# A change to a kernel

A Trainium2 kernel in raw Bass for eight cores. Each change is traced through the code before it is run; then its result is given, and at the end why.

## The inputs

From the reference program:

~~~python
D_MODEL = 1024
BATCH = 32
SEQ = 256
DEPTH = 4
DEC_BATCH = 2
DEC_SEQ = 1024
GRID_W = 64
N_MIXERS = 2
EXPAND = 2
D_INNER = EXPAND * D_MODEL
CONV_K = 31
RET_HEADS = 4
RET_DK = D_MODEL // RET_HEADS
RET_DV = D_INNER // RET_HEADS
CHUNK = 128
ROPE_BASE = 10000.0
EPS = 1e-6
N_CONV = (DEPTH + 1) // 2
N_RET = DEPTH // 2
def setup_inputs(seed: int = 0) -> dict:
    key = jax.random.key(seed)
    ks = jax.random.split(key, 24)
    f32 = jnp.float32
    nrm = lambda k, shape, s: jax.random.normal(k, shape, f32) * s
    base_decay = np.log(-np.log(1.0 - 2.0 ** (-5.0 - np.arange(RET_HEADS)))).astype(np.float32)
    return {
        "x_prompt": nrm(ks[0], (BATCH, SEQ, D_MODEL), 1.0),
        "x_sample": nrm(ks[1], (DEC_BATCH, DEC_SEQ, D_MODEL), 1.0),
        "c": nrm(ks[2], (DEC_BATCH, D_MODEL), 1.0),
        "state_ret": nrm(ks[3], (DEC_BATCH, N_RET, 2, RET_HEADS, RET_DK, RET_DV), 0.5),
        "c_ctx": nrm(ks[4], (D_MODEL,), 1.0),
        "ada_w": nrm(ks[5], (DEPTH, D_MODEL, 3 * D_MODEL), D_MODEL ** -0.5),
        "ada_b": nrm(ks[6], (DEPTH, 3 * D_MODEL), 0.01),
        "norm_g": 1.0 + nrm(ks[7], (DEPTH, D_MODEL), 0.01),
        "final_norm_g": 1.0 + nrm(ks[8], (D_MODEL,), 0.01),
        "conv_w_in": nrm(ks[9], (N_CONV, D_MODEL, 3 * D_INNER), D_MODEL ** -0.5),
        "conv_dw": nrm(ks[10], (N_CONV, CONV_K, D_INNER), CONV_K ** -0.5),
        "conv_dw_b": nrm(ks[11], (N_CONV, D_INNER), 0.01),
        "conv_ln_g": 1.0 + nrm(ks[12], (N_CONV, D_INNER), 0.01),
        "conv_ln_b": nrm(ks[13], (N_CONV, D_INNER), 0.01),
        "conv_w_out": nrm(ks[14], (N_CONV, D_INNER, D_MODEL), D_INNER ** -0.5),
        "ret_w_in": nrm(ks[15], (N_RET, D_MODEL, 2 * D_MODEL + 2 * D_INNER), D_MODEL ** -0.5),
        "ret_log_decay": jnp.asarray(base_decay)[None, None, :] + nrm(ks[16], (N_RET, 2, RET_HEADS), 0.1),
        "ret_gn_g": 1.0 + nrm(ks[17], (N_RET, D_INNER), 0.01),
        "ret_w_out": nrm(ks[18], (N_RET, D_INNER, D_MODEL), D_INNER ** -0.5),
    }
~~~

## The kernel

This version passes the check below. Parts that the changes do not touch are left out, as marked.

~~~python
import numpy as np
from contextlib import ExitStack
import concourse.bass as bass
import concourse.mybir as mybir
from concourse.bass_utils import run_bass_kernel_spmd
F32 = mybir.dt.float32
BF16 = mybir.dt.bfloat16
AF = mybir.ActivationFunctionType
ALU = mybir.AluOpType
D = 1024
DI = 2048
T = 1280
SEG = 256
NSEG = 5
KW = 31
NPH = 4
# ... lines 17 to 19 left out
SEGM = 64
H = 4
NL = 4
EPS = 1e-6
BLKS = [(0, 512), (512, 512), (1024, 256)]
BI = range(3)
UPW = NSEG * SEGW
YW = NSEG * SEGM
# ... lines 28 to 35 left out
    def mark(self, key):
        self.n += self.step
        self.table[key] = self.n
        return self.sem, self.step
# ... lines 40 to 45 left out
    def wait_ge(self, count, key):
        v = count.at(key)
        if v > self.passed.get(count.name, 0):
            self.passed[count.name] = v
            self.e.wait_ge(count.sem, v)
class Banks:
    def __init__(self):
        self.where = {}
# ... lines 54 to 59 left out
        return self.put(key, min(ring, key=lambda b: (self.age.get(b, 0), b)))
# ... lines 61 to 63 left out
        before = self.holder.get(bank)
        self.holder[bank] = key
        self.where[key] = bank
        return bank, before
class Draft:
    def wait_ge(self, sem, v):
        return self
    def then_inc(self, sem, v):
        return self
    def matmul(self, *a, **k):
        return self
# ... lines 75 to 144 left out
def build_program():
# ... lines 146 to 150 left out
    prm_d = din("prm", [128, NPRM])
# ... lines 152 to 154 left out
    cdw_d = din("cdw", [2, 128, 64 * NTAP * NPH])
# ... lines 156 to 163 left out
    with ExitStack() as es:
        def sb(name, shape, dt):
            return es.enter_context(nc.sbuf_tensor(name, shape, dt))
        XT = sb("XT", [128, 8, T], F32)
        HT = sb("HT", [128, 8, T], BF16)
        PRM = sb("PRM", [128, NPRM], F32)
        CONDT = sb("CONDT", [128, 16], F32)
        SCT = sb("SCT", [128, 8, 2], BF16)
# ... lines 172 to 178 stand in the diff
        WB = [sb(f"WB{i}", [128, 4096], BF16) for i in range(2)]
        ADA = [sb(f"ADA{i}", [128, 8, 128], BF16) for i in range(2)]
        RSB = sb("RSB", [128, 512], F32)
        TF = [sb(f"TF{i}", [128, 512], F32) for i in range(4)]
        TB = [sb(f"TB{i}", [128, 512], BF16) for i in range(4)]
        FST = [sb(f"FST{i}", [128, 2, 512], F32) for i in range(2)]
        SMALL = sb("SMALL", [128, 64], F32)
        LG = sb("LG", [128, 24], F32)
        EPSC = sb("EPSC", [128, 1], F32)
        COLS = sb("COLS", [128, 4, 8], F32)
        ARF = sb("ARF", [128, 3584], F32)
        AR = sb("AR", [128, 38016], BF16)
        ps = [es.enter_context(nc.psum_tensor(f"ps{i}", [128, 512], F32)) for i in range(8)]
        psb = [ps[i][:].bitcast(BF16) for i in range(8)]
        PSTAT = 5
        PSTATS = (5, 4, 5)
        CONV = (0, 1, 2, 3, 4, 6, 7)
        TAIL = (0, 1, 2, 3, 6, 7)
        STEPS = [(ft, bi) for bi in BI for ft in range(8)]
        ALL = tuple(range(8))
# ... lines 199 to 208 left out
        UPF = [WB[i][:, 0:2880].rearrange("p (c f w) -> p c f w", c=2, f=NPH) for i in range(2)]
# ... lines 210 to 213 left out
        TAPS = ARF[:, 0:64 * NTAP * NPH]
# ... lines 215 to 217 left out
        V = [AR[:, i * 5120:(i + 1) * 5120].rearrange("p (t v) -> p t v", t=10) for i in range(2)]
        R1 = AR[:, 10240:15360].rearrange("p (r t) -> p r t", r=4)
        KS = AR[:, 15360:20480].rearrange("p (t w k) -> p t w k", t=10, w=2)
        ST = [AR[:, 20480 + i * 4096:24576 + i * 4096].rearrange("p (r d v) -> p r d v", r=4, d=2) for i in range(2)]
        QS = AR[:, 28672:32768].rearrange("p (r w d t) -> p r w d t", r=4, w=2, d=2)
        SG = AR[:, 32768:37888].rearrange("p (t v) -> p t v", t=10)
        PT = [x.rearrange("p (j i) -> p j i", j=2) for x in (TB[0][:], TB[1][:], TB[2][:], TB[3][:], RSB[:].bitcast(BF16)[:, 0:512])]
        COS = ARF[:, 0:1024]
        SIN = ARF[:, 1024:2048]
        DT = ARF[:, 2048:2560]
        WQ = ARF[:].bitcast(BF16)[:, 5120:5632].rearrange("p (w i) -> p w i", w=2)
        E1 = ARF[:, 2816:2944]
        E2 = ARF[:, 2944:3072]
        DIJ = ARF[:, 3072:3200]
        FS = [FST[0], FST[1]]
# ... lines 233 to 238 stand in the diff
            o, ww = POFF[name]
            return PRM[:, o + a:o + a + (ww - a if w is None else w)]
        isS = prm("isS")
        def x_done(l, kt, bi):
            return ("free", ("o", l, kt, bi) if l % 2 == 0 else ("o", l, H - 1, kt, bi))
        def rsb(l, bi):
            t0, n = BLKS[bi]
# ... lines 246 to 250 left out
        def conv_out(ct, bi):
            a, w = 128 * bi, BLKS[bi][1] // 4
            return C[:, ct, :, a:a + w]
        def by_phase(tile, bi):
            return tile[:, :BLKS[bi][1]].rearrange("p (f t) -> p f t", f=NPH)
        def chunks_of(rows):
            return rows.rearrange("p t (f m) -> p f t m", f=NPH)
        pe_done = Count(nc, "pe_done")
        act_done = Count(nc, "act_done")
        dve_done = Count(nc, "dve_done")
        pool_done = Count(nc, "pool_done")
# ... lines 262 to 275 left out
        c_in = [Count(nc, f"c_in{k}", 16) for k in range(2)]
# ... lines 277 to 279 left out
        y_out = [Count(nc, f"y_out{k}", 16) for k in range(4)]
        counts = [pe_done, act_done, dve_done, pool_done, prm_in, cond_in, *wo_in, wo3_in, *wx_in, *wg_in, *cwo_in, rope_in, taps_in, *u4_in, *c_in,
                  *x_in, *ada0_in, *wa_in, *wb_in, *ada_in, *ext_in, *st_out[0], *st_out[1], *y_out]
        banks = Banks()
        def ada_slot(l, ot):
            return ot % 4
# ... lines 286 to 295 stand in the diff
            return wx_in[ct - 2] if l == 0 and ct in (2, 3) else wa_in[ct % 2]
        def mods_after(pr, k):
            return 0 if pr == 0 and k < 3 else 2 if k == 3 and 1 <= pr <= 5 else 1
        GATES = [(ct, bi) for ct in range(12) for bi in BI] + [(ct, bi) for bi in BI for ct in range(12, 16)]
        def gate_weights(ct):
            return WA[ct // 2 % 2][:, ct % 2]
        def todo_of(l):
            return [(l, ot) for ot in range(16, 24) if l % 2 == 0] + [(l + 1, ot) for ot in range(24 if l % 2 == 0 else 16) if l < 3]
        def tensor_program(e):
            q = Stream(e)
            todo = []
            def claim(key, at=None, ring=None):
                bank, before = banks.take_of(key, ring) if at is None else banks.put(key, at)
                for c in (act_done, dve_done):
                    if ("free", before) in c.table:
                        q.wait_ge(c, ("free", before))
                return ps[bank]
            def mod_group(l, ot):
                pm = claim(("mod", l, ot), ring=ALL if l == 2 and ot < 16 else CONV if l or ot >= 16 else TAIL)
# ... lines 315 to 325 left out
            def mod_drain(k):
                for _ in range(min(k, len(todo))):
                    mod_group(*todo.pop(0))
            def rms_sum(l, kt, bi):
                n = BLKS[bi][1]
                pst = claim(("ms", l, bi), at=PSTATS[bi]) if kt == 0 else ps[PSTATS[bi]]
                q.wait_ge(pool_done, "ones")
                q.wait_ge(act_done, ("sq", l, bi, kt))
                e.matmul(pst[:, :n], lhsT=ONESD[:], rhs=TB[kt % 4][:, :n], start=(kt == 0), stop=(kt == 7)).then_inc(*pe_done.mark(("sqmm", l, bi, kt)))
# ... lines 335 to 337 left out
            def conv_ab(l, ct, bi):
                t0, n = BLKS[bi]
                for w_, name in ((0, "a"), (1, "b")):
                    pa = claim((name, l, ct, bi), ring=CONV)
                    q.wait_ge(ab_in(l, ct), ("ab", l, ct))
                    q.wait_ge(act_done, ("ht", l, bi, 7))
# ... lines 344 to 358 left out
            def tail(l, out, last_zt=None):
                for i, (ft, bi) in enumerate(STEPS):
                    out(ft, bi)
                    if i >= 3:
                        rms_sum(l + 1, *STEPS[i - 3])
                    if i == 4 and last_zt is not None:
                        last_zt()
                for kt, bi in STEPS[-3:]:
                    rms_sum(l + 1, kt, bi)
            def conv_layer(l):
# ... lines 369 to 372 left out
                for pr in range(8):
                    if pr + 1 < 8:
                        for k in range(2):
                            for bi in BI:
                                conv_ab(l, 2 * pr + 2 + k, bi)
                            mod_drain(mods_after(pr, k))
# ... lines 379 to 403 stand in the diff
                q.wait_ge(cwo_in[ft], l)
                q.wait_ge(dve_done, ("z", l, 12, bi))
                for c in range(15):
                    if c > 12:
                        q.wait_ge(dve_done, ("z", l, c, bi))
                    e.matmul(by_phase(po, bi), lhsT=wv[:, c, :], rhs=conv_out(c, bi), start=(c == 0), stop=False)
                q.wait_ge(dve_done, ("z", l, 15, bi))
                e.matmul(by_phase(po, bi), lhsT=wv[:, 15, :], rhs=conv_out(15, bi), start=False, stop=True).then_inc(*pe_done.mark(("o", l, ft, bi)))
            def ret_qk(l, h, which, bi):
                t0, n = BLKS[bi]
                for x in range(2):
                    pq = claim(("qk", l, h, which, bi, x), ring=ALL if h else CONV)
                    q.wait_ge(act_done, ("ht", l, bi, 7))
# ... lines 417 to 421 left out
            def ret_vg(l, h, which, t):
                pv = claim(("vg", l, h, which, t), ring=ALL if (h, which) != (0, 0) else CONV)
                q.wait_ge(act_done, ("ht", l, t // 4, 7))
# ... lines 425 to 428 left out
                e.matmul(pv[:], lhsT=HT[:, 7, t * 128:(t + 1) * 128], rhs=wv[:, 7, :], start=False, stop=True).then_inc(*pe_done.mark(("vg", l, h, which, t)))
# ... lines 430 to 453 left out
            def ret_kv(l, h, d, r):
                for dkt in range(2):
                    pp = claim(("kv", l, h, d, r, dkt), ring=ALL)
                    q.wait_ge(act_done, ("ks", l, h, r))
                    q.wait_ge(act_done, ("free", ("vg", l, h, 0, 2 * r + 1)))
                    e.matmul(pp[:], lhsT=KS[:, 2 * r, d, dkt * 128:(dkt + 1) * 128], rhs=V[h % 2][:, 2 * r, :], start=True, stop=False)
                    e.matmul(pp[:], lhsT=KS[:, 2 * r + 1, d, dkt * 128:(dkt + 1) * 128], rhs=V[h % 2][:, 2 * r + 1, :], start=False, stop=True).then_inc(*pe_done.mark(("kv", l, h, d, r, dkt)))
            def ret_o(l, h, r):
                for c in range(2):
# ... lines 463 to 466 left out
                    last = e.matmul(po[:], lhsT=PT[r][:, 1, c * 128:(c + 1) * 128], rhs=V[h % 2][:, 2 * r, :], start=False, stop=(r == 4))
                    if r < 4:
                        q.wait_ge(dve_done, ("qs", l, h, r))
                        for d in range(2):
                            q.wait_ge(act_done, ("st", l, h, d, r))
                            for dkt in range(2):
                                last = e.matmul(po[:], lhsT=QS[:, r, d, dkt, c * 128:(c + 1) * 128], rhs=ST[d][:, r, dkt, :], start=False, stop=(d == 1 and dkt == 1))
                    last.then_inc(*pe_done.mark(("ro", l, h, t)))
# ... lines 475 to 483 left out
            def ret_out(l, h, ft, bi):
# ... lines 485 to 488 left out
                if h < 3:
                    q.wait_ge(wo_in[ft // 2 % 2], (l, h, ft // 2))
# ... lines 491 to 496 left out
                e.matmul(pov, lhsT=w[:, 3], rhs=chunks_of(V[h % 2][:, ta:tb, 384:512]), start=False, stop=True).then_inc(*pe_done.mark(("o", l, h, ft, bi)))
            def ret_layer(l):
# ... lines 499 to 503 left out
                for h in range(H):
                    ret_kt(l, h, 0)
                    ret_kt(l, h, 3)
                    for s in range(NSEG):
# ... lines 508 to 520 left out
                        if h == H - 1:
                            mod_drain(2)
                    for r in range(NSEG):
# ... lines 524 to 535 left out
                        if h == H - 1:
                            mod_drain(1)
                mod_drain(1)
# ... lines 539 to 551 left out
        def scalar_program(e):
            q = Stream(e)
            def rms_square(l, kt, bi):
# ... lines 555 to 567 left out
                e.activation(out=TB[kt % 4][:, :n], in_=XT[:, kt, t0:t0 + n], func=AF.Square).then_inc(*act_done.mark(("sq", l, bi, kt)))
            def rms_rs(l, bi):
                n = BLKS[bi][1]
                q.wait_ge(pe_done, ("sqmm", l, bi, 7))
                q.wait_ge(pool_done, "ones")
# ... lines 573 to 575 left out
                e.activation(out=rs, in_=ps[PSTATS[bi]][:, :n], func=AF.Ln, bias=EPSC[:], scale=1.0).then_inc(*act_done.mark(("free", ("ms", l, bi))))
                q.wait_ge(act_done, ("free", ("ms", l, bi)))
                e.activation(out=rs, in_=rs, func=AF.Exp, scale=-0.5).then_inc(*act_done.mark(("rs", l, bi)))
            def rms_ht(l, kt, bi):
# ... lines 580 to 582 left out
                if l % 2 == 0:
                    to, of = HT[:, kt, t0:t0 + n], TF[kt % 4][:, :n]
                else:
                    to = chunks_of(HT[:, kt, t0:t0 + n].rearrange("p (t i) -> p t i", i=128))
                    of = TF[kt % 4][:, :n].rearrange("p (f t m) -> p f t m", t=n // 128, m=32)
                e.activation(out=to, in_=of, func=AF.Identity, bias=sh, scale=1.0).then_inc(*act_done.mark(("ht", l, bi, kt)))
# ... lines 589 to 592 left out
            def conv_sigmoid(l, ct, bi):
                n = BLKS[bi][1]
                i = AB.index((ct, bi))
# ... lines 596 to 599 left out
                if i >= 2:
                    q.wait_ge(dve_done, ("free", ("a", l) + AB[i - 2]))
                e.activation(out=SIG[i % 2][:, :n], in_=ps[banks.where[("b", l, ct, bi)]][:, :n], func=AF.Sigmoid).then_inc(*act_done.mark(("free", ("b", l, ct, bi))))
            def conv_evict(l, j, ct):
                c, sl = ct % 2, ct // 2 % 2
                for g in range(4):
                    q.wait_ge(pe_done, ("y", l, ct, g))
# ... lines 607 to 620 stand in the diff
                    if i == 1 and last_z is not None:
                        last_z()
                    if i == 11:
                        rms_rs(l + 1, 0)
                    if i >= 12 and l + 1 < NL:
                        rms_ht(l + 1, *STEPS[i - 12])
                    if i == 19:
                        rms_rs(l + 1, 1)
                if l + 1 < NL:
                    for kt in range(4, 8):
                        rms_ht(l + 1, kt, 1)
                rms_rs(l + 1, 2)
                if l + 1 < NL:
                    for kt in range(8):
                        rms_ht(l + 1, kt, 2)
            def conv_layer(l, j):
# ... lines 637 to 644 left out
                        for kt in range(8):
                            rms_ht(l, kt, 2)
                for pr in range(8):
                    if pr + 1 < 8:
                        for ct in (2 * pr + 2, 2 * pr + 3):
                            for bi in BI:
# ... lines 651 to 658 stand in the diff
                    e.activation(out=m2[:, :n], in_=m2[:, :n], func=AF.Ln).then_inc(*act_done.mark(("cln", l, bi)))
                    q.wait_ge(act_done, ("cln", l, bi))
                    e.activation(out=RS[:, BLKS[bi][0]:BLKS[bi][0] + n], in_=m2[:, :n], func=AF.Exp, scale=-0.5).then_inc(*act_done.mark(("crs", l, bi)))
                for i, (ct, bi) in enumerate(GATES):
                    t0, n = BLKS[bi]
                    q.wait_ge(pe_done, ("g", l, ct, bi))
                    if i >= 2:
                        q.wait_ge(dve_done, ("z", l) + GATES[i - 2])
                    e.activation(out=TB[2 * (i % 2)][:, :n], in_=ps[banks.where[("g", l, ct, bi)]][:, :n], func=AF.Silu).then_inc(*act_done.mark(("free", ("g", l, ct, bi))))
                    q.wait_ge(dve_done, ("t1", l, ct, bi))
                    e.activation(out=TB[2 * (i % 2) + 1][:, :n], in_=TF[i % 4][:, :n], func=AF.Silu, scale=prm("lng", j * 16 + ct, 1), bias=prm("lnb", j * 16 + ct, 1)).then_inc(*act_done.mark(("yb", l, ct, bi)))
                ret_columns(l + 1, j)
                ret_decays(l + 1, 0)
                tail(l)
            def ret_columns(l, j):
                q.wait_ge(prm_in, "prm")
                e.activation(out=LG[:, 0:8], in_=prm("ld", j * 8, 8), func=AF.Exp).then_inc(*act_done.mark(("lg0", l)))
                q.wait_ge(dve_done, ("lg", l))
                for h in range(H):
                    lgf, lgb = LG[:, h:h + 1], LG[:, 4 + h:5 + h]
                    e.activation(out=COLS[:, h, 0:1], in_=prm("c127mp"), func=AF.Exp, scale=lgf)
                    e.activation(out=COLS[:, h, 1:2], in_=prm("c255mp"), func=AF.Exp, scale=lgf)
                    e.activation(out=COLS[:, h, 2:3], in_=prm("cp"), func=AF.Exp, scale=lgb)
                    e.activation(out=COLS[:, h, 3:4], in_=prm("c128pp"), func=AF.Exp, scale=lgb)
                    e.activation(out=COLS[:, h, 4:5], in_=lgf, func=AF.Exp, scale=256.0)
                    e.activation(out=COLS[:, h, 5:6], in_=lgb, func=AF.Exp, scale=256.0).then_inc(*act_done.mark(("cols", l, h)))
            def ret_decays(l, h):
# ... lines 686 to 692 left out
                e.activation(out=E2, in_=prm("dneg"), func=AF.Exp, scale=lgb).then_inc(*act_done.mark(("e2", l, h)))
# ... lines 694 to 698 left out
                e.activation(out=WQ[:, 1, 128:256], in_=prm("row128mi"), func=AF.Exp, scale=lgb).then_inc(*act_done.mark(("decays", l, h)))
            def ret_r1(l, h, which):
                t0, n = BLKS[2]
                for x in range(2):
                    q.wait_ge(pe_done, ("qk", l, h, which, 2, x))
                    e.activation(out=R1[:, which * 2 + x, t0:t0 + n], in_=ps[banks.where[("qk", l, h, which, 2, x)]][:, :n], func=AF.Copy,
                                 scale=0.0625 if which else 1.0).then_inc(*act_done.mark(("free", ("qk", l, h, which, 2, x))))
                act_done.table[("r1", l, h, which, 2)] = act_done.n
            def ret_v(l, h, t):
# ... lines 708 to 710 left out
                e.activation(out=V[h % 2][:, t, :], in_=ps[banks.where[("vg", l, h, 0, t)]][:], func=AF.Copy).then_inc(*act_done.mark(("free", ("vg", l, h, 0, t))))
            def ret_gate(l, h, t):
# ... lines 713 to 715 left out
                e.activation(out=SG[:, t, :], in_=ps[banks.where[("vg", l, h, 1, t)]][:], func=AF.Silu).then_inc(*act_done.mark(("free", ("vg", l, h, 1, t))))
            def ret_ks(l, h, r):
# ... lines 718 to 725 left out
                e.activation(out=KS[:, 2 * r + 1, 1, :], in_=pb[:, 256:512], func=AF.Identity, scale=COLS[:, h, 3:4]).then_inc(*act_done.mark(("free", ("kt", l, h, r))))
                act_done.table[("ks", l, h, r)] = act_done.n
            def ret_state(l, h, d, r):
# ... lines 729 to 734 left out
                e.activation(out=ST[d][:, r], in_=FS[d][:], func=AF.Identity, scale=isS).then_inc(*act_done.mark(("st", l, h, d, r)))
            def ret_last_state(l, h):
                for d in range(2):
                    q.wait_ge(dve_done, ("s", l, h, d, 0 if d else 3))
                    for dkt in range(2):
# ... lines 740 to 742 left out
                        e.activation(out=FS[d][:, dkt, :], in_=ps[banks.where[k]][:], func=AF.Copy).then_inc(*act_done.mark(("free", k)))
                    act_done.table[("s", l, h, d, 4)] = act_done.n
            def ret_sqrt(l, h, r):
# ... lines 746 to 748 left out
                e.activation(out=SMALL[:, b0 + 16:b0 + 18], in_=mv[:, :, 1], func=AF.Sqrt, bias=EPSC[:], scale=1.0).then_inc(*act_done.mark(("sd", l, h, r)))
# ... lines 750 to 813 left out
        def vector_program(e):
            q = Stream(e)
            todo = []
            def pbank(key):
                return ps[banks.where[key]]
            def mod_add(l, ot):
                q.wait_ge(pe_done, ("mod", l, ot))
                e.tensor_tensor(out=MODS[l][:, ot, :], in0=pbank(("mod", l, ot))[:, 0:2], in1=prm("adab", l * 24 + ot, 1).broadcast_to([128, 2]), op=ALU.add).then_inc(*dve_done.mark(("free", ("mod", l, ot))))
                if l > 0 and ot == (23 if l % 2 else 15):
                    q.wait_ge(dve_done, ("free", ("mod", l, ot)))
                    e.tensor_scalar(out=GMS[l][:], in0=MODS[l][:, 8:16, :], scalar1=1.0, scalar2=None, op0=ALU.add).then_inc(*dve_done.mark(("gm1", l)))
                    q.wait_ge(dve_done, ("gm1", l))
                    e.tensor_tensor(out=GMS[l][:], in0=GMS[l][:], in1=prm("ng", l * 8, 8).unsqueeze(2).broadcast_to([128, 8, 2]), op=ALU.mult).then_inc(*dve_done.mark(("gm", l)))
            def first_scale(kt):
                q.wait_ge(dve_done, ("free", ("mod", 0, 8 + kt)))
                e.scalar_tensor_tensor(out=GMS[0][:, kt, :], in0=MODS[0][:, 8 + kt, :], scalar=1.0, in1=prm("ng", kt, 1).broadcast_to([128, 2]), op0=ALU.add, op1=ALU.mult).then_inc(*dve_done.mark(("gm", 0, kt)))
            def mod_drain(k):
                for _ in range(min(k, len(todo))):
                    mod_add(*todo.pop(0))
            def rms_scale(l, kt, bi):
# ... lines 834 to 842 left out
                if l < NL:
                    q.wait_ge(dve_done, ("gm", l) if l else ("gm", l, kt))
                    if bi > 0 or kt >= 4:
                        q.wait_ge(act_done, ("ht", l, bi, kt - 4) if kt >= 4 else ("ht", l, bi - 1, kt + 4))
                elif bi > 0 or kt >= 4:
                    q.wait_ge(y_out[kt % 4], (bi, kt - 4) if kt >= 4 else (bi - 1, kt + 4))
                e.scalar_tensor_tensor(out=TF[kt % 4][:, :n], in0=XT[:, kt, t0:t0 + n], scalar=g, in1=rsb(l, bi), op0=ALU.mult, op1=ALU.mult).then_inc(*dve_done.mark(("xn", l, bi, kt)))
            def conv_band(l, ct, g):
# ... lines 851 to 855 left out
                e.tensor_tensor(out=DGM[ct % 2][:, g].rearrange("p j (f c) -> p (j f) c", c=32), in0=ID32[:].unsqueeze(1).broadcast_to([128, 36, 32]),
                                in1=w.unsqueeze(2).broadcast_to([128, 36, 32]), op=ALU.mult).then_inc(*dve_done.mark(("dg", l, ct, g)))
            def conv_u(l, ct, bi):
                n = BLKS[bi][1]
                c, sl = ct % 2, ct // 2 % 2
                i = AB.index((ct, bi))
                q.wait_ge(pe_done, ("a", l, ct, bi))
                q.wait_ge(act_done, ("free", ("b", l, ct, bi)))
                if ct >= 4:
                    q.wait_ge(u4_in[sl], ("u4", l, ct // 2 - 2))
                to = UP[sl][:, c, :, segments(bi), LPAD:LPAD + SEGM]
                a = pbank(("a", l, ct, bi))[:, :n].rearrange("p (f s m) -> p f s m", f=NPH, m=SEGM)
                b = SIG[i % 2][:, :n].rearrange("p (f s m) -> p f s m", f=NPH, m=SEGM)
                e.tensor_tensor(out=to, in0=a, in1=b, op=ALU.mult).then_inc(*dve_done.mark(("free", ("a", l, ct, bi))))
            def conv_pads(l, ct):
                u = UP[ct // 2 % 2][:, ct % 2]
# ... lines 872 to 894 stand in the diff
                e.tensor_scalar(out=m2[:, :n], in0=m2[:, :n], scalar1=0.0, scalar2=EPS, op0=ALU.max, op1=ALU.add).then_inc(*dve_done.mark(("cvar", l, bi)))
# ... lines 896 to 901 stand in the diff
                i = GATES.index((ct, bi))
                q.wait_ge(act_done, ("yb", l, ct, bi))
                e.tensor_tensor(out=conv_out(ct, bi), in0=by_phase(TB[2 * (i % 2) + 1], bi), in1=by_phase(TB[2 * (i % 2)], bi), op=ALU.mult).then_inc(*dve_done.mark(("z", l, ct, bi)))
            def out_add(l, key, ft, bi):
                t0, n = BLKS[bi]
                q.wait_ge(pe_done, key)
                e.scalar_tensor_tensor(out=XT[:, ft, t0:t0 + n], in0=pbank(key)[:, :n], scalar=MODS[l][:, 16 + ft, cond_of(bi):cond_of(bi) + 1], in1=XT[:, ft, t0:t0 + n], op0=ALU.mult, op1=ALU.add).then_inc(*dve_done.mark(("free", key)))
            def tail(l, add):
                for i, (ft, bi) in enumerate(STEPS):
                    add(ft, bi)
                    if i >= 12:
                        rms_scale(l + 1, *STEPS[i - 12])
                for kt, bi in STEPS[12:]:
                    rms_scale(l + 1, kt, bi)
            def conv_layer(l, j):
                if l > 0:
                    q.wait_ge(pe_done, ("zt", l - 1, H - 1, 4))
                q.wait_ge(pool_done, ("up0", l))
# ... lines 920 to 929 left out
                for pr in range(7):
                    for k in range(2):
                        ct = 2 * pr + 2 + k
                        for bi in BI:
                            conv_u(l, ct, bi)
                        conv_pads(l, ct)
# ... lines 936 to 946 stand in the diff
                conv_var(l, 2)
                conv_shift(l, 1)
                conv_shift(l, 2)
                for i, (ct, bi) in enumerate(GATES):
                    t0, n = BLKS[bi]
                    if i >= 4:
                        q.wait_ge(act_done, ("yb", l) + GATES[i - 4])
                    q.wait_ge(dve_done, ("nmr", l, 2))
                    e.tensor_tensor(out=by_phase(TF[i % 4], bi), in0=conv_out(ct, bi), in1=by_phase(RS[:, t0:t0 + n], bi), op=ALU.mult).then_inc(*dve_done.mark(("t0", l, ct, bi)))
                    q.wait_ge(dve_done, ("t0", l, ct, bi))
                    e.tensor_tensor(out=TF[i % 4][:, :n], in0=TF[i % 4][:, :n], in1=NMR[:, t0:t0 + n], op=ALU.add).then_inc(*dve_done.mark(("t1", l, ct, bi)))
                    if i >= 1:
                        conv_z(l, *GATES[i - 1])
# ... lines 960 to 963 left out
                tail(l, lambda ft, bi: out_add(l, ("o", l, ft, bi), ft, bi))
            def ret_columns(l):
                q.wait_ge(act_done, ("lg0", l))
                e.tensor_scalar(out=LG[:, 16:24], in0=LG[:, 0:8], scalar1=1.0, scalar2=None, op0=ALU.mult).then_inc(*dve_done.mark(("lg2", l)))
                q.wait_ge(dve_done, ("lg2", l))
                e.tensor_scalar(out=LG[:, 0:8], in0=LG[:, 16:24], scalar1=-1.0, scalar2=None, op0=ALU.mult)
                e.tensor_scalar(out=LG[:, 8:16], in0=LG[:, 16:24], scalar1=-128.0, scalar2=None, op0=ALU.mult)
                e.tensor_tensor(out=DIJ, in0=prm("dpos"), in1=prm("dneg"), op=ALU.subtract).then_inc(*dve_done.mark(("lg", l)))
                for h in range(H):
                    q.wait_ge(act_done, ("cols", l, h))
                    e.tensor_scalar(out=COLS[:, h, 4:6], in0=COLS[:, h, 4:6], scalar1=isS, scalar2=None, op0=ALU.mult).then_inc(*dve_done.mark(("colsS", l, h)))
            def ret_decays(l, h):
                q.wait_ge(act_done, ("e2", l, h))
                e.tensor_tensor(out=E1, in0=E1, in1=prm("mge"), op=ALU.mult)
                e.tensor_tensor(out=E2, in0=E2, in1=prm("mle"), op=ALU.mult).then_inc(*dve_done.mark(("m2", l, h)))
# ... lines 979 to 982 left out
                e.tensor_tensor(out=DT[:, 256:384], in0=E1, in1=E2, op=ALU.add).then_inc(*dve_done.mark(("dt", l, h)))
            def ret_rope(l, h, which, bi):
# ... lines 985 to 993 left out
                else:
                    q.wait_ge(act_done, ("ht", l, 2, 7))
                for y, (a, b) in enumerate(((k1, k2), (k2, k1))):
                    e.scalar_tensor_tensor(out=TF[0][:, :n], in0=pbank(a)[:, :n], scalar=ks, in1=COS[:, t0:t0 + n], op0=ALU.mult, op1=ALU.mult).then_inc(*dve_done.mark((m, y, 0)))
                    e.scalar_tensor_tensor(out=TF[1][:, :n], in0=pbank(b)[:, :n], scalar=ks, in1=SIN[:, t0:t0 + n], op0=ALU.mult, op1=ALU.mult).then_inc(*dve_done.mark((m, y, 1)))
                    q.wait_ge(dve_done, (m, y, 1))
                    e.tensor_tensor(out=R1[:, which * 2 + y, t0:t0 + n], in0=TF[0][:, :n], in1=TF[1][:, :n], op=ALU.add if y else ALU.subtract).then_inc(*dve_done.mark((m, y, 2)))
# ... lines 1001 to 1003 left out
            def ret_pt(l, h, r):
# ... lines 1005 to 1011 left out
                e.tensor_tensor(out=PT[r].rearrange("p j i -> p (j i)"), in0=pbank(("sc", l, h, r))[:], in1=DT, op=ALU.mult).then_inc(*dve_done.mark(("pt", l, h, r)))
                dve_done.table[("free", ("sc", l, h, r))] = dve_done.n
            def ret_qs(l, h, r):
# ... lines 1015 to 1020 left out
                e.tensor_tensor(out=QS[:, r, 1], in0=qv, in1=WQ[:, 1].unsqueeze(1).broadcast_to([128, 2, 256]), op=ALU.mult).then_inc(*dve_done.mark(("qs", l, h, r)))
            def ret_state(l, h, d, r):
# ... lines 1023 to 1026 left out
                for dkt in range(2):
                    k = ("kv", l, h, d, r, dkt)
                    q.wait_ge(pe_done, k)
                    if not first:
                        q.wait_ge(st_out[d][dkt], (l, h, before))
                        q.wait_ge(dve_done, ("free", ("kv", l, h, d, before, dkt)))
                    e.scalar_tensor_tensor(out=FS[d][:, dkt, :], in0=FS[d][:, dkt, :], scalar=COLS[:, h, 4 + d:5 + d], in1=pbank(k)[:], op0=ALU.mult, op1=ALU.add).then_inc(*dve_done.mark(("free", k)))
                dve_done.table[("s", l, h, d, r)] = dve_done.n
            def ret_norm(l, h, r):
# ... lines 1036 to 1039 left out
                for c in range(2):
                    q.wait_ge(pe_done, ("ro", l, h, 2 * r + c))
                    e.bn_stats(out=st6[c], in_=pbank(("ro", l, h, 2 * r + c))[:]).then_inc(*dve_done.mark(("bs6", l, h, r, c)))
# ... lines 1043 to 1045 left out
                for c in range(2):
# ... lines 1047 to 1051 left out
                    q.wait_ge(act_done, ("free", ("vg", l, h, 1, t)))
                    q.wait_ge(dve_done, ("mv", l, h, r))
                    e.scalar_tensor_tensor(out=TF[2 + c][:], in0=pbank(("ro", l, h, t))[:], scalar=mv[c][:, 0:1], in1=SG[:, t, :], op0=ALU.subtract, op1=ALU.mult).then_inc(*dve_done.mark(("free", ("ro", l, h, t))))
                q.wait_ge(act_done, ("sd", l, h, r))
                e.reciprocal(out=sd, in_=sd).then_inc(*dve_done.mark(("rsd", l, h, r)))
            def ret_layer(l):
# ... lines 1058 to 1060 left out
                for h in range(H):
                    for s in range(NSEG):
                        if s > 0 and h in (1, 2):
                            for ft in (2 * s - 2, 2 * s - 1):
                                for bi in BI:
                                    out_add(l, ("o", l, h - 1, ft, bi), ft, bi)
# ... lines 1067 to 1071 left out
                        if h == H - 1:
                            mod_drain(2)
                    for r in range(NSEG):
# ... lines 1075 to 1078 left out
                            for which, bi in QKS[r]:
                                if bi < 2:
                                    ret_rope(l, h + 1, which, bi)
                        else:
                            for ft in OUTS[r]:
                                for bi in BI:
                                    out_add(l, ("o", l, h - 1, ft, bi), ft, bi)
# ... lines 1086 to 1091 stand in the diff
            for kt in range(8):
                mod_add(0, 8 + kt)
                first_scale(kt)
                mod_add(0, kt)
                rms_scale(0, kt, 0)
            for l in range(NL):
                todo.extend(todo_of(l))
# ... lines 1099 to 1102 left out
        def gpsimd_program(e):
# ... lines 1104 to 1121 left out
            def mod_drain(k):
                for _ in range(min(k, len(todo))):
                    mod_load(*todo.pop(0))
# ... lines 1125 to 1136 left out
            def conv_layer(l, j):
# ... lines 1138 to 1147 left out
                e.memset(WB[1][:, 0:2880], 0.0).then_inc(*pool_done.mark(("up0", l)))
                if l > 0:
                    mod_drain(4)
                    conv_wab(l, j, 2)
                    conv_wab(l, j, 3)
                for pr in range(8):
                    for k in range(2):
                        if pr < 6:
                            conv_wab(l, j, 2 * pr + 4 + k)
                        if pr < 7:
                            mod_drain(mods_after(pr, k))
                    if (l, pr) == (0, 0):
                        mod_drain(4)
                    for k in range(2):
                        mod_drain(mods_after(pr, 2 + k))
# ... lines 1163 to 1166 left out
            def conv_wo(l, j, ft):
                q.wait_ge(pe_done, ("y", l, 15, 3))
                if ft == 7:
                    q.wait_ge(c_in[0], ("c", l, 6))
                e.dma_start(out=CWO[ft], in_=cwout_d[j, ft], max_dma_last_dim=4096).then_inc(*cwo_in[ft].mark(l))
# ... lines 1172 to 1194 left out
            def ret_layer(l, j):
# ... lines 1196 to 1209 left out
                mod_drain(14)
                for c in (2, 3):
                    ret_wo(l, j, 2, c)
                    mod_drain(1)
                q.wait_ge(pe_done, ("sc", l, 3, 4))
                q.wait_ge(dve_done, ("qs", l, 3, 2))
# ... lines 1216 to 1223 stand in the diff
            for l in range(NL):
                todo.extend(todo_of(l))
                if l % 2 == 0:
                    conv_layer(l, l // 2)
                else:
                    ret_layer(l, l // 2)
        def sync_program(e):
# ... lines 1231 to 1236 left out
            def conv_layer(l, j):
# ... lines 1238 to 1242 left out
                for pr in range(9):
                    sl = pr % 2
                    if pr < 8:
                        for ct in (2 * pr, 2 * pr + 1):
                            q.wait_ge(dve_done, ("pads", l, ct))
                            q.wait_ge(dve_done, ("free", ("a", l, ct, 2)))
                        if pr >= 2:
                            q.wait_ge(pe_done, ("y", l, 2 * pr - 3, 3))
                        for g in range(4):
                            for f in range(NPH):
                                e.dma_start(out=U4F[sl][32 * f:32 * f + 32, :, g, :], in_=UPF[sl][32 * g:32 * g + 32, :, f, :]).then_inc(*u4_in[sl].mark(("u4", l, pr)))
# ... lines 1254 to 1260 stand in the diff
                q.wait_ge(dve_done, ("t1", l - 1, 15, 2))
                q.wait_ge(pe_done, ("g", l - 1, 0, 0))
                e.dma_start(out=ARF[:, 0:2048], in_=rope_d.rearrange("p a t -> p (a t)")).then_inc(*rope_in.mark(l))
                for h in range(H):
                    for d in (1, 0):
                        if h > 0:
                            for dkt in range(2):
                                q.wait_ge(st_out[d][dkt], (l, h - 1, 4))
                        e.dma_start(out=FST[d][:], in_=ext_d[j, d, h].rearrange("(t p) v -> p t v", p=128)).then_inc(*ext_in[d].mark((l, h)))
# ... lines 1270 to 1272 left out
            e.dma_start(out=PRM[:], in_=prm_d[:]).then_inc(*prm_in.mark("prm"))
            e.dma_start(out=CONDT[:], in_=cond_d[:]).then_inc(*cond_in.mark("cond"))
            for bi, (t0, n) in enumerate(BLKS):
# ... lines 1276 to 1283 left out
            for bi, (t0, n) in enumerate(BLKS):
                for kt in range(8):
                    q.wait_ge(dve_done, ("xn", NL, bi, kt))
                    e.dma_start(out=yT_v[:, kt, t0:t0 + n], in_=TF[kt % 4][:, :n]).then_inc(*y_out[kt % 4].mark((bi, kt)))
# ... lines 1288 to 1372 left out
~~~

## The check

Each version is built for the chip and then run in the instruction-level simulator with its race detector on. The run must end, and the outputs must be finite and agree with the reference within bounds. A version can fail by a data race, a semaphore race, a deadlock, NaN or inf, wrong values, a read of memory that it has not written, or a refusal by the build. The simulator fills memory that was never written with NaN and refuses most reads of bytes that still belong to an earlier tile. The race detector takes semaphore waits and drains, with what follows from them, as order. Queue order serves between TensorE's matmuls and transposes, except in the row-tile case below; on another engine it does not order a compute instruction's write after an earlier compute instruction's read, whatever the distance. It also counts as data races, when nothing orders them, two engines on one PSUM bank and 32-partition quadrant, reads included; two matmuls from different row tiles of one tiling mode into one bank and quadrant; and two Pool instructions in which different Q7 cores both read or both write the same 16 partitions, the cores being counted from each operand's start partition. A wait on an engine's compute instruction covers its earlier compute instructions. Most reads of SBUF or PSUM bytes last written under another tensor's name are refused, padding included.

## Change 1, to the kernel above

~~~diff
--- before.py
+++ after.py
@@ -172,7 +172,7 @@
         IDB = sb("IDB", [128, 128], BF16)
         ID32 = sb("ID32", [128, 32], BF16)
         ONESD = sb("ONESD", [128, 128], BF16)
-        ONESI = sb("ONESI", [128, 128], BF16)
+        ONESI = sb("ONESI", [128, 4, 128], BF16)
         MODS = [sb(f"MOD{i}", [128, 24, 2], F32) for i in range(NL)]
         GMS = [sb(f"GM{i}", [128, 8, 2], F32) for i in range(NL)]
         WA = [sb(f"WA{i}", [128, 2, 8, 128], BF16) for i in range(2)]
@@ -233,6 +233,7 @@
         WO3 = AR[:, 10240:14336].rearrange("p (c n) -> p c n", c=4)
         CADA = [ADA[0][:], ADA[1][:]] + [FST[i][:].rearrange("p d v -> p (d v)").bitcast(BF16)[:, k * 1024:(k + 1) * 1024].rearrange("p (k m) -> p k m", k=8) for i in range(1) for k in range(2)]
         WADA = [WB[0][:, k * 1024:(k + 1) * 1024].rearrange("p (k m) -> p k m", k=8) for k in range(4)]
+        PARTS = [FST[1][:].rearrange("p d v -> p (d v)").bitcast(BF16)[:, i * 320:(i + 1) * 320] for i in range(4)]
         SIG = [FST[1][:, i, :] for i in range(2)]
         WO = [ADA[i][:].rearrange("p k m -> p (k m)").rearrange("p (c n) -> p c n", c=4) for i in range(2)]
         def prm(name, a=0, w=None):
@@ -286,10 +287,7 @@
         def ada_tile(l, ot):
             return (WADA if l == 2 and ot < 16 else CADA)[ada_slot(l, ot)]
         PAIR0 = [(ct, bi) for bi in BI for ct in range(2)]
-        SUMS = [(bi, ct) for cts in (range(12), range(12, 16)) for bi in BI for ct in cts]
         AB = PAIR0 + [(ct, bi) for ct in range(2, 16) for bi in BI]
-        def sq_done(l, i):
-            return (dve_done if i % 2 else act_done), ("csq", l) + SUMS[i]
         def ab_weights(l, ct, w):
             return CADA[2 * (ct - 2) + w] if l == 0 and ct in (2, 3) else WA[ct % 2][:, w]
         def ab_in(l, ct):
@@ -379,25 +377,29 @@
                     for k in range(2):
                         conv_dw(l, 2 * pr + k)
                         mod_drain(mods_after(pr, 2 + k))
-                for bi in BI:
-                    claim(("mean", l, bi), ring=CONV)
-                    claim(("c2", l, bi), ring=CONV)
-                for i, (bi, ct) in enumerate(SUMS):
-                    n = BLKS[bi][1]
-                    p1, p2 = ps[banks.where[("mean", l, bi)]], ps[banks.where[("c2", l, bi)]]
-                    for k in range(2):
-                        q.wait_ge(c_in[k], ("c", l, (4 if ct < 12 else 6) + k))
-                    e.matmul(by_phase(p1, bi), lhsT=ONESI[:], rhs=conv_out(ct, bi), start=(ct == 0), stop=(ct == 15)).then_inc(*pe_done.mark(("meanmm", l, bi, ct)))
-                    q.wait_ge(*sq_done(l, i))
-                    e.matmul(p2[:, :n], lhsT=ONESI[:], rhs=TB[i % 4][:, :n], start=(ct == 0), stop=(ct == 15)).then_inc(*pe_done.mark(("csqmm", l, i)))
-                for ct, bi in GATES:
+                conv_gates(l, GATES[:3])
+                conv_sums(l)
+                conv_gates(l, GATES[3:])
+                tail(l, lambda ft, bi: conv_o(l, ft, bi))
+            def conv_gates(l, tiles):
+                for ct, bi in tiles:
                     t0, n = BLKS[bi]
                     pg = claim(("g", l, ct, bi), ring=CONV)
                     q.wait_ge(wg_in[ct % 4], ("g", l, ct))
                     for kt in range(7):
                         e.matmul(pg[:, :n], lhsT=gate_weights(ct)[:, kt, :], rhs=HT[:, kt, t0:t0 + n], start=(kt == 0), stop=False)
                     e.matmul(pg[:, :n], lhsT=gate_weights(ct)[:, 7, :], rhs=HT[:, 7, t0:t0 + n], start=False, stop=True).then_inc(*pe_done.mark(("g", l, ct, bi)))
-                tail(l, lambda ft, bi: conv_o(l, ft, bi))
+            def conv_sums(l):
+                for bi, (t0, n) in enumerate(BLKS):
+                    w = n // 4
+                    for x, name in enumerate(("mean", "c2")):
+                        pv = claim((name, l, bi), ring=ALL)
+                        q.wait_ge(dve_done, "onesi")
+                        q.wait_ge(dve_done, ("low", l, x))
+                        for f in range(NPH):
+                            e.matmul(pv[:, f * w:(f + 1) * w], lhsT=ONESI[:, f], rhs=PARTS[2 * x][:, 128 * bi:128 * bi + w], start=True, stop=False)
+                            last = e.matmul(pv[:, f * w:(f + 1) * w], lhsT=ONESI[:, f], rhs=PARTS[2 * x + 1][:, 128 * bi:128 * bi + w], start=False, stop=True)
+                        last.then_inc(*pe_done.mark((name, l, bi)))
             def conv_o(l, ft, bi):
                 wv = CWO[ft].rearrange("p (c m) -> p c m", c=16)
                 po = claim(("o", l, ft, bi), ring=TAIL)
@@ -607,14 +609,11 @@
                     if ct >= 4:
                         q.wait_ge(c_in[sl], ("c", l, ct // 2 - 2))
                     e.activation(out=Y4[sl][:, c, g, :], in_=ps[banks.where[("y", l, ct, g)]][:, :YW], func=AF.Identity,
+                                 bias=prm("dwb", j * 64 + ct * 4 + g, 1), scale=1.0).then_inc(*act_done.mark(("y4", l, ct, g)))
+                    if ct > 0:
+                        q.wait_ge(dve_done, ("sumsq", l, ct - 1, g))
+                    e.activation(out=TB[g][:, :YW], in_=ps[banks.where[("y", l, ct, g)]][:, :YW], func=AF.Square,
                                  bias=prm("dwb", j * 64 + ct * 4 + g, 1), scale=1.0).then_inc(*act_done.mark(("free", ("y", l, ct, g))))
-            def conv_square(l, i):
-                bi, ct = SUMS[i]
-                for k in range(2):
-                    q.wait_ge(c_in[k], ("c", l, (4 if ct < 12 else 6) + k))
-                if i >= 4:
-                    q.wait_ge(pe_done, ("csqmm", l, i - 4))
-                e.activation(out=by_phase(TB[i % 4], bi), in_=conv_out(ct, bi), func=AF.Square).then_inc(*act_done.mark(("csq", l, bi, ct)))
             def tail(l, last_z=None):
                 for i, (kt, bi) in enumerate(STEPS):
                     rms_square(l + 1, kt, bi)
@@ -651,8 +650,6 @@
                                 conv_sigmoid(l, ct, bi)
                     for ct in (2 * pr, 2 * pr + 1):
                         conv_evict(l, j, ct)
-                for i in range(0, 48, 2):
-                    conv_square(l, i)
                 for bi, (t0, n) in enumerate(BLKS):
                     q.wait_ge(dve_done, ("cvar", l, bi))
                     m2 = TF[2 * (bi % 2) + 1]
@@ -872,23 +869,47 @@
                 q.wait_ge(dve_done, ("free", ("a", l, ct, 1)))
                 e.tensor_scalar(out=u[:, :, 1:4, 0:LPAD], in0=u[:, :, 0:3, SEGM:SEGM + LPAD], scalar1=isS, scalar2=None, op0=ALU.mult)
                 e.tensor_scalar(out=u[:, :, 0:3, SEGM + LPAD:SEGW], in0=u[:, :, 1:4, LPAD:2 * LPAD], scalar1=isS, scalar2=None, op0=ALU.mult).then_inc(*dve_done.mark(("pads", l, ct)))
-            def conv_square(l, i):
-                bi, ct = SUMS[i]
-                for k in range(2):
-                    q.wait_ge(c_in[k], ("c", l, (4 if ct < 12 else 6) + k))
-                if i >= 4:
-                    q.wait_ge(pe_done, ("csqmm", l, i - 4))
-                e.tensor_tensor(out=by_phase(TB[i % 4], bi), in0=conv_out(ct, bi), in1=conv_out(ct, bi), op=ALU.mult).then_inc(*dve_done.mark(("csq", l, bi, ct)))
+            def conv_total(l, j, ct, g):
+                acc = TF[g % 2][:, :YW]
+                y = pbank(("y", l, ct, g))[:, :YW]
+                bias = prm("dwb", j * 64 + ct * 4 + g, 1)
+                q.wait_ge(pe_done, ("y", l, ct, g))
+                if ct == 0 and g < 2:
+                    q.wait_ge(act_done, ("ht", l, 2, 7))
+                    e.tensor_scalar(out=acc, in0=y, scalar1=bias, scalar2=None, op0=ALU.add).then_inc(*dve_done.mark(("free", ("y", l, ct, g))))
+                else:
+                    q.wait_ge(dve_done, ("free", ("y", l, ct, g - 2) if g > 1 else ("y", l, ct - 1, g + 2)))
+                    e.scalar_tensor_tensor(out=acc, in0=y, scalar=bias, in1=acc, op0=ALU.add, op1=ALU.add).then_inc(*dve_done.mark(("free", ("y", l, ct, g))))
+            def conv_total_sq(l, ct, g):
+                acc = TF[2 + g % 2][:, :YW]
+                q.wait_ge(act_done, ("free", ("y", l, ct, g)))
+                if ct == 0 and g < 2:
+                    e.tensor_copy(out=acc, in_=TB[g][:, :YW]).then_inc(*dve_done.mark(("sumsq", l, ct, g)))
+                else:
+                    q.wait_ge(dve_done, ("sumsq", l, ct, g - 2) if g > 1 else ("sumsq", l, ct - 1, g + 2))
+                    e.tensor_tensor(out=acc, in0=TB[g][:, :YW], in1=acc, op=ALU.add).then_inc(*dve_done.mark(("sumsq", l, ct, g)))
+            def conv_halves(l):
+                for x, key in enumerate(("y", "sumsq")):
+                    a, b = TF[2 * x][:, :YW], TF[2 * x + 1][:, :YW]
+                    hi, lo = PARTS[2 * x], PARTS[2 * x + 1]
+                    q.wait_ge(dve_done, ("sumsq", l, 15, 3))
+                    q.wait_ge(dve_done, ("free", ("a", l, 15, 2)))
+                    e.tensor_tensor(out=a, in0=a, in1=b, op=ALU.add).then_inc(*dve_done.mark(("total", l, x)))
+                    q.wait_ge(dve_done, ("total", l, x))
+                    e.tensor_copy(out=hi, in_=a).then_inc(*dve_done.mark(("high", l, x)))
+                    q.wait_ge(dve_done, ("high", l, x))
+                    e.tensor_tensor(out=lo, in0=a, in1=hi, op=ALU.subtract).then_inc(*dve_done.mark(("low", l, x)))
             def conv_var(l, bi):
                 t0, n = BLKS[bi]
                 mu, m2 = TF[2 * (bi % 2)], TF[2 * (bi % 2) + 1]
-                q.wait_ge(pe_done, ("meanmm", l, bi, 15))
+                q.wait_ge(pe_done, ("mean", l, bi))
+                q.wait_ge(dve_done, ("low", l, 1))
                 if bi == 2:
                     q.wait_ge(dve_done, ("nmr", l, 0))
                 e.tensor_copy(out=mu[:, :n], in_=pbank(("mean", l, bi))[:, :n]).then_inc(*dve_done.mark(("free", ("mean", l, bi))))
                 q.wait_ge(dve_done, ("free", ("mean", l, bi)))
                 e.tensor_tensor(out=m2[:, :n], in0=mu[:, :n], in1=mu[:, :n], op=ALU.mult).then_inc(*dve_done.mark(("mu2", l, bi)))
-                q.wait_ge(pe_done, ("csqmm", l, SUMS.index((bi, 15))))
+                q.wait_ge(pe_done, ("c2", l, bi))
                 q.wait_ge(dve_done, ("mu2", l, bi))
                 e.tensor_tensor(out=m2[:, :n], in0=pbank(("c2", l, bi))[:, :n], in1=m2[:, :n], op=ALU.subtract).then_inc(*dve_done.mark(("free", ("c2", l, bi))))
                 q.wait_ge(dve_done, ("free", ("c2", l, bi)))
@@ -896,6 +917,9 @@
             def conv_shift(l, bi):
                 t0, n = BLKS[bi]
                 q.wait_ge(act_done, ("crs", l, bi))
+                if bi == 2:
+                    for k in range(2):
+                        q.wait_ge(c_in[k], ("c", l, 6 + k))
                 e.scalar_tensor_tensor(out=NMR[:, t0:t0 + n], in0=TF[2 * (bi % 2)][:, :n], scalar=-1.0, in1=RS[:, t0:t0 + n], op0=ALU.mult, op1=ALU.mult).then_inc(*dve_done.mark(("nmr", l, bi)))
             def conv_z(l, ct, bi):
                 t0, n = BLKS[bi]
@@ -936,11 +960,16 @@
                         mod_drain(mods_after(pr, k))
                     for k in range(2):
                         for g in range(4):
+                            conv_total(l, j, 2 * pr + k, g)
                             conv_band(l, 2 * pr + 2 + k, g)
+                            conv_total_sq(l, 2 * pr + k, g)
                         mod_drain(mods_after(pr, 2 + k))
-                mod_drain(2)
-                for i in range(1, 48, 2):
-                    conv_square(l, i)
+                for ct in (14, 15):
+                    for g in range(4):
+                        conv_total(l, j, ct, g)
+                        conv_total_sq(l, ct, g)
+                    mod_drain(1)
+                conv_halves(l)
                 conv_var(l, 0)
                 conv_var(l, 1)
                 conv_shift(l, 0)
@@ -1086,6 +1115,11 @@
                             mod_drain(1)
                 mod_drain(1)
                 tail(l, lambda ft, bi: out_add(l, ("o", l, H - 1, ft, bi), ft, bi))
+            e.memset(ONESI[:], 0.0).then_inc(*dve_done.mark("zeros"))
+            q.wait_ge(dve_done, "zeros")
+            for f in range(3):
+                e.memset(ONESI[32 * f:32 * f + 32, f], 1.0 / DI)
+            e.memset(ONESI[96:128, 3], 1.0 / DI).then_inc(*dve_done.mark("onesi"))
             q.wait_ge(prm_in, "prm")
             e.tensor_copy(out=IDB[:], in_=prm("ident")).then_inc(*dve_done.mark("idb"))
             e.tensor_copy(out=ID32[:], in_=prm("id32")).then_inc(*dve_done.mark("id32"))
@@ -1216,8 +1250,7 @@
                 e.dma_start(out=WO3.rearrange("p c n -> p (c n)"), in_=rwout_d[j, 3], max_dma_last_dim=4096).then_inc(*wo3_in.mark(l))
                 mod_drain(6)
             e.memset(ONESD[:], 1.0 / D)
-            e.memset(EPSC[:], EPS)
-            e.memset(ONESI[:], 1.0 / DI).then_inc(*pool_done.mark("ones"))
+            e.memset(EPSC[:], EPS).then_inc(*pool_done.mark("ones"))
             for k in range(4):
                 for o in (8 + 2 * k, 2 * k):
                     e.dma_start(out=ADA0[:, o:o + 2], in_=adaw_d[0, o:o + 2].rearrange("o p x -> p o x")).then_inc(*ada0_in[k].mark("w"))
@@ -1254,7 +1287,7 @@
                     if pr >= 1:
                         c0, s0 = 2 * pr - 2, (pr - 1) % 2
                         for g in range(4):
-                            q.wait_ge(act_done, ("free", ("y", l, c0 + 1, g)))
+                            q.wait_ge(act_done, ("y4", l, c0 + 1, g))
                             for f in range(NPH):
                                 e.dma_start(out=C[32 * g:32 * g + 32, c0:c0 + 2, f, :], in_=Y4[s0][32 * f:32 * f + 32, :, g, :]).then_inc(*c_in[s0].mark(("c", l, pr - 1)))
             def ret_layer(l, j):
~~~

### Trace

1. Hunks, in order.
- ONESI grows from [128,128] to [128,4,128] BF16.
- PARTS is added: four 320-column BF16 views of FST[1], which also holds SIG.
- SUMS and `sq_done` go.
- Tensor: per-tile mean and square matmuls become `conv_gates(l, GATES[:3])`, `conv_sums` (six banks, ring ALL), then the remaining gates.
- Scalar: `conv_evict` reads each y bank twice, Identity to Y4 (mark "y4") and Square to TB[g] (mark "free"). `conv_square` goes.
- Vector: `conv_total` reads the y bank into TF[0..1], `conv_total_sq` adds TB[g] into TF[2..3], and `conv_halves` writes PARTS. `conv_var` and `conv_shift` waits change. The DVE loop is interleaved.
- ONESI memsets move from Pool to DVE.
- Sync: the wait before the C stores becomes "y4".

2. Does ONESI have a complete writer before its reader? DVE zeroes it, waits on "zeros", writes 1/DI at partitions 32f of plane f for f = 0, 1, 2 and 3, and marks "onesi" on the last. `conv_sums` waits `("onesi")`, and a wait on a compute instruction covers the engine's earlier compute instructions. The start partitions are 0, 32, 64 and 96. Pool still marks "ones" after ONESD and EPSC. Closed.

3. Is PARTS safe on top of SIG and FST[1]? It spans 4 x 320 BF16 = 2560 of FST[1]'s 4096 bytes per partition, so all of SIG[0] and part of SIG[1]. `conv_halves` waits on `("free", ("a", l, 15, 2))`, the last SIG reader. The ACT writes of SIG precede those reads through the wait on "free" of b. The next layer's FST[1] load waits on dve "t1" of (15,2), which follows `conv_var(l, 2)` and so pe "c2" of bi 2, the last PARTS matmul. Closed.

4. Are the `conv_sums` shapes right? YW = 5 x 64 = 320. For bi 0, w = 128 at column 0; for bi 1, 128 at column 128; for bi 2, 64 at column 256, ending at 320. The outputs f*w fill 512, 512 and 256 columns. Each f is a finished start/stop pair before the next start. The Trainium skill's PSUM page says `first_mm` clears bits over the bank and not data, so earlier columns keep their sums. Closed.

5. Are the TB[g] reuses ordered? For ct = 0, the earlier TB contents were rms squares; their PE readers are covered by the wait on "sqmm" kt 7 in `rms_rs`. For ct = 1 and a later ct = 8, ACT waits on dve "sumsq" of (ct-1, g) before Square. For ct = 15, `conv_halves` waits on "sumsq" of (15,3), and the gate Silu on TB comes after "cvar", which follows that. The TF chains step by two: (0,2) waits on (0,0), and (1,0) waits on (0,2). Closed.

6. Who reads the y banks, and in what order? ACT, in `conv_evict`: `q.wait_ge(pe_done, ("y", l, ct, g))`, then Identity from `ps[banks.where[("y", l, ct, g)]]`, then Square from the same bank. DVE, in `conv_total`: `q.wait_ge(pe_done, ("y", l, ct, g))`, then `tensor_scalar` or `scalar_tensor_tensor` with `in0=y`, the same bank. Both cover all 128 partitions, so every quadrant is shared. Does anything order the two reads?

7. First trip, (ct, g) = (0, 0). DVE waits on pe "y" (0,0) and on act ("ht", l, 2, 7), an ACT mark made before any eviction. Earlier in the DVE queue, `conv_u` for ct 2 and 3 waits on act "free" of b (2, bi) and b (3, bi); ACT issues those sigmoids before `conv_evict(0)`, so they do not cover it. Neither "y4" nor "free" of y (0,0) is awaited before the DVE read; only `conv_total_sq`, issued afterwards, waits on `("free", ("y", l, ct, g))`. In the other direction, ACT at ct = 0 has `if ct > 0` false, and nothing waits on the DVE mark. Both reads are released by the same PE increment.

8. Middle trip, (5, 1). DVE waits on its own mark for (4, 3) and on pe "y" (5,1). Through `conv_total_sq(5, 0)` it knows ACT has finished (5,0), not (5,1). ACT waits on "sumsq" (4,1) before Square (5,1), and Identity (5,1) has only the PE wait and a C-store wait. The pair is unordered again. Last trip, (15, 3): the same, with DVE knowing ACT only through (15,2). The printed bodies of both functions are complete, so no left-out line sits between the wait and the read.

9. Does a pair of reads matter? The Trainium skill's PSUM page states that two different engines on one bank and quadrant at once collide, ScalarE reads against VectorE reads included, and the check counts reads as well. So the first y tile of layer 0 is a bank conflict that nothing orders.

10. Are both readers awaited when the bank is claimed again? `claim` loops over act_done and dve_done and waits on ("free", key) in each table. Both engines mark ("free", ("y", ...)), ACT on Square and DVE on `conv_total`, so the next matmul into the bank is ordered after both. The sync change to "y4" is enough, because the C stores read only Y4. Both close.

11. Do the banks suffice for the sums? Three gates are claimed, then six sums from eight banks. The line that updates `age` is left out; if it is a tick of the last claim, the five other banks go to mean and c2 of bi 0 and 1 and mean of bi 2. The sixth, c2 of bi 2, would then take the bank of g (0,0). Its free mark comes from ACT's Silu, issued after the loop waiting on "cvar" of all three bi, and "cvar" 2 needs c2 of bi 2. That would be a cycle, but it lies far later in the run and rests on unseen lines.

12. Weighing: the ACT and DVE reads of the first y bank are unordered on every schedule and occur early in layer 0. The possible bank cycle comes only after all sixteen convolution tiles. The forecast is a data race on a PSUM bank, met first.

Verdict before the run: it fails with a data race (chance of passing: 3 in 100).

### Result

The version failed with a data race.

~~~text
PsumBankConflict: PSUM bank conflict (core 0): DVE READ(ps0) and the earlier Activation READ(ps0) both use PSUM bank 0, partitions 0-31, and nothing orders them: the earlier instruction is Activation instruction #68 and engine DVE is only synchronized with Activation instructions through #67.
Prior Instruction I-11429 : ACT Activation out=[dt.bfloat16@AR_set+35456:[[38016, 128], [1, 320]]] in=[dt.float32@ps0_set:[[512, 128], [1, 320]], dt.float32@PRM_set+136:[[1309, 128], [1, 1]], 1, 0] func=ActivationFunctionType.Identity  update:S[act_done]++1
Current Instruction I-14592 : DVE TensorScalarPtr out=[dt.float32@TF0_set:[[512, 128], [1, 320]]] in=[dt.float32@ps0_set:[[512, 128], [1, 320]], dt.float32@PRM_set+136:[[1309, 128], [1, 1]]] op0=AluOpType.add reverse0=False op1=AluOpType.bypass reverse1=False apply_transpose=False is_tensor_scalar_addr=False is_scalar_tensor_tensor=False is_tensor_tensor_scan=False negate_second_output=False  update:S[dve_done]++1
~~~

## Trying a fix

Step 7 found it: Activation #68 is the Identity of `conv_evict` on ps0, and DVE's `conv_total` read knows only #67. A wait on ACT's "free" mark orders DVE after Identity and Square. Step 11's likely nine-bank cycle is cut by claiming two gates before the six sums.

~~~diff
--- before.py
+++ after.py
@@ -378,7 +378,7 @@
                         conv_dw(l, 2 * pr + k)
                         mod_drain(mods_after(pr, 2 + k))
-                conv_gates(l, GATES[:3])
+                conv_gates(l, GATES[:2])
                 conv_sums(l)
-                conv_gates(l, GATES[3:])
+                conv_gates(l, GATES[2:])
                 tail(l, lambda ft, bi: conv_o(l, ft, bi))
             def conv_gates(l, tiles):
@@ -873,4 +873,5 @@
                 acc = TF[g % 2][:, :YW]
                 y = pbank(("y", l, ct, g))[:, :YW]
+                q.wait_ge(act_done, ("free", ("y", l, ct, g)))
                 bias = prm("dwb", j * 64 + ct * 4 + g, 1)
                 q.wait_ge(pe_done, ("y", l, ct, g))
~~~

Each y bank is now read by ACT twice and then by DVE. ACT's Square waits only for the previous tile's "sumsq", which is earlier in the DVE queue, so no cycle arises. Two gates and six sums fit eight banks, provided the hidden `age` is claim order. The remaining risk is overlap of RS or NMR with Y4 in left-out lines, since ACT lost its C-store waits; the wait for bi 2 in `conv_shift` suggests this was handled. Chance of passing: 84 in 100.

The patched version passed the check.

The run confirms the patch; it was not run on a chip. The wait on Square's "free" mark cures the overlap, since both ScalarE reads need covering. It gives up the two engines' overlap on one y tile. The gate hunk guesses at left-out `age` lines, moves one gate behind the sums, and is not proven alone. "ACT lost its C-store waits" is too wide: `conv_evict` keeps `q.wait_ge(c_in[sl], ("c", l, ct // 2 - 2))`.

## Why change 1 failed

Two readers of one PSUM bank and 32-partition quadrant on different engines need an order between the reads themselves, not only after the matmul that filled the bank. Before the change ScalarE was the only reader of a y bank. The rule comes from the check and from the Trainium skill's page on PSUM: where such reads overlap, the error is raised and colliding readers mostly get wrong data. On trn2 the kernel would be exposed whenever the two reads coincide.

The trace in hindsight. The forecast was right. Steps 6 to 8 decided it and hold.

Step 11 rested on the left-out `age` lines and stayed a doubt. The failing run stopped before reaching that place. The patched version claims two gates before the six sums, eight banks in all, so the sums need not reuse a gate's bank if the ring follows age. Its pass does not show whether three gates would have hung, which was not run.

To carry over. When a change gives a PSUM bank a second reader on another engine in the same 32-partition quadrant, look for a wait, direct or through a chain of waits, that orders one read after the other: a shared wait on the matmul releases both at once, and reads on two engines also collide.
